# A change to a kernel

A Trainium2 kernel in Tile. Each change is traced through the code before it is run; then its result is given, and at the end why.

## The inputs

From the reference program:

~~~python
D_MODEL = 2048
BATCH = 1
SEQ = 512
DEPTH = 1
CHUNK = 64
PLE_DIM = 256
EPS = 1e-6
A_HEADS = 8
A_HEAD_DIM = 128
A_WIDTH = A_HEADS * A_HEAD_DIM
IDX_HEADS = 16
IDX_DIM = 64
TOPK_MAX = 256
R_HEADS = 8
R_KEY_DIM = 128
R_VAL_DIM = 128
R_WIDTH = R_HEADS * R_VAL_DIM
ROPE_BASE = 10000.0
N_BUCKETS = 32
MAX_DISTANCE = 128
SPLITS = (A_WIDTH, A_WIDTH, A_WIDTH, A_WIDTH,
          IDX_HEADS * IDX_DIM, IDX_DIM, IDX_HEADS,
          R_HEADS * R_KEY_DIM, R_HEADS * R_KEY_DIM,
          R_WIDTH, R_WIDTH,
          D_MODEL, D_MODEL)
IN_WIDTH = int(sum(SPLITS))
SPLIT_POINTS = tuple(int(s) for s in np.cumsum(SPLITS)[:-1])
kernel_name = 'hybrid_dsa_retention_gated_block'
_drawn_inputs = setup_inputs
def setup_inputs(seed: int = 0) -> dict:
    key = jax.random.key(seed)
    ks = jax.random.split(key, 14)
    f32 = jnp.float32
    x = jax.random.normal(ks[0], (BATCH, SEQ, D_MODEL), f32)
    p = jax.random.normal(ks[1], (DEPTH, BATCH, SEQ, PLE_DIM), f32)
    offsets = jax.random.randint(ks[2], (BATCH, 1), 0, 64) * CHUNK
    positions = (offsets + jnp.arange(SEQ)[None, :]).astype(jnp.int32)
    w_in = jax.random.normal(ks[3], (DEPTH, D_MODEL, IN_WIDTH), f32) * D_MODEL ** -0.5
    norm_gain = 1.0 + 0.02 * jax.random.normal(ks[4], (DEPTH, D_MODEL), f32)
    w_a_out = jax.random.normal(ks[5], (DEPTH, A_WIDTH, D_MODEL), f32) * A_WIDTH ** -0.5
    w_b_out = jax.random.normal(ks[6], (DEPTH, R_WIDTH, D_MODEL), f32) * R_WIDTH ** -0.5
    w_o = jax.random.normal(ks[7], (DEPTH, D_MODEL, D_MODEL), f32) * D_MODEL ** -0.5
    ret_gn_gain = 1.0 + 0.02 * jax.random.normal(ks[8], (DEPTH, R_WIDTH), f32)
    w_ple = jax.random.normal(ks[9], (DEPTH, PLE_DIM, D_MODEL), f32) * PLE_DIM ** -0.5
    w_ple_gate = jax.random.normal(ks[10], (DEPTH, D_MODEL, D_MODEL), f32) * D_MODEL ** -0.5
    rel_bias = 0.5 * jax.random.normal(ks[11], (N_BUCKETS, A_HEADS), f32)
    final_gain = 1.0 + 0.02 * jax.random.normal(ks[12], (D_MODEL,), f32)
    return {'x': x, 'p': p, 'positions': positions, 'w_in': w_in, 'norm_gain': norm_gain,
            'w_a_out': w_a_out, 'w_b_out': w_b_out, 'w_o': w_o, 'ret_gn_gain': ret_gn_gain,
            'w_ple': w_ple, 'w_ple_gate': w_ple_gate, 'rel_bias': rel_bias,
            'final_gain': final_gain}
def setup_inputs(seed=0):
    import zlib
    import numpy as np
    out = dict(_drawn_inputs(seed))
    spreads = {}
    factors = {'norm_gain': 4.383, 'ret_gn_gain': 8.0, 'rel_bias': 3.247, 'final_gain': 2.908}
    for name, (base, spread) in spreads.items():
        noise = np.random.default_rng([zlib.crc32(name.encode()), seed]).standard_normal(out[name].shape)
        drawn = base * np.exp(spread * noise) if base else spread * noise
        out[name] = __import__('jax').numpy.asarray(drawn.astype(out[name].dtype))
    for name, factor in factors.items():
        out[name] = (out[name] * factor).astype(out[name].dtype)
    return out
~~~

## The kernel

This version passes the check below. Parts that the changes do not touch are left out, as marked.

~~~python
import collections
import contextlib
import heapq
import math
import concourse.bass as bass
import concourse.tile as tile
from concourse import mybir
from concourse.expressions import RuntimeValue
F32 = mybir.dt.float32
F32R = mybir.dt.float32r
BF = mybir.dt.bfloat16
F16 = mybir.dt.float16
# ... lines 13 to 16 left out
L = 512
# ... lines 18 to 20 left out
NT = L // 128
# ... lines 22 to 33 left out
    fast = False
# ... lines 35 to 39 left out
    fast = True
# ... lines 41 to 53 left out
def block_kernel(tc, flag, cfg, xT, pT, posb, posq, w_in, w_v, w_r0, w_r1, w_ik, w_a, w_b, w_o, w_ple, w_gate,
# ... lines 55 to 57 left out
    fast = cfg.fast
    un_x, un_a, un_m, un_r, un_p = (1.0 / (cfg.w * v) for v in (cfg.x, cfg.a, cfg.m, cfg.r, cfg.p))
    with contextlib.ExitStack() as ctx:
        cp = ctx.enter_context(tc.tile_pool(name="consts", bufs=1))
        up = ctx.enter_context(tc.tile_pool(name="slots", bufs=cfg.u_bufs))
# ... lines 63 to 76 left out
        def P(name):
            return pp.tile([128, L], F32, name=name, tag="p")
# ... lines 79 to 83 left out
        def tok(t):
            return slice(128 * t, 128 * t + 128)
# ... lines 86 to 91 left out
        columns = [0]
        def column(n=1):
            c = slice(columns[0], columns[0] + n)
# ... lines 95 to 115 left out
        state = {"raw": 0, "split": 0, "rate": BG_RATE, "hold": False, "owed": False, "banks": False, "turn": False}
        in_raws, in_big, added = set(), set(), set()
        def raw(src, k0, nk, cols, plus=None):
            raws.append((src, k0, nk, cols, plus))
            return len(raws) - 1
        def block(src, chunks, cols=128):
            ids, k0 = [], 0
            for nk in chunks:
                ids.append(len(units))
                units.append((raw(src, k0, nk, cols), None, nk, cols))
                k0 += nk
            return ids
        def block_pair(s1, s2):
# ... lines 129 to 132 left out
            for r, plus in ((t, b11), (w11, b12), (w21, None), (w22, None), (t, w21), (t, None), (w11, None)):
                units.append((r, plus, 8, 128))
            return list(range(first, first + 7))
        def block_wide_pair(s1, s2):
# ... lines 137 to 142 left out
            for r, plus in ((t, (s1, 0)), (w11, None), (w21, None), (w22, None), (t, (s1, 8)), (t, None), (s, None)):
                units.extend((r[n], plus and (plus[0], plus[1] + k), 2, 512) for n, k in enumerate(ks))
# ... lines 145 to 147 left out
        def add_block(r, b):
            src, k0 = b
            _, _, nk, cols, _ = raws[r]
# ... lines 151 to 201 left out
        todo = collections.deque()
# ... lines 203 to 211 left out
        def step():
# ... lines 213 to 215 left out
            f = todo.popleft() if todo else None
# ... lines 217 to 222 left out
        def drain():
            while todo or soon:
# ... lines 225 to 227 left out
        def gemms(jobs, ahead=None, order=None, each=None, apart=0):
            pss = [P(j[4]) for j in jobs]
# ... lines 230 to 232 left out
            for s in order:
                if s < apart:
# ... lines 235 to 237 left out
                    for term in range(3):
                        for ps, seq, (_, w, parts, c, _) in zip(pss, seqs, jobs):
# ... lines 240 to 245 left out
                for ps, seq, (_, w, parts, c, _) in zip(pss, seqs, jobs):
# ... lines 247 to 259 left out
            return pss
        ALL = slice(0, L)
        def gemm(ids, parts, name, c=ALL, order=None, each=None):
            return gemms([(ids, slice(0, 128), parts, c, name)], order=order, each=each)[0]
        LO, HI = slice(0, 256), slice(256, 512)
        PRODUCTS = ("s3", "a11", "a12", "s4", "s2", "a22", "s1")
        RUNS = [(n, part) for part, ns in enumerate(((0, 1), (0, 1), (2, 3), (2, 3, 4), (4, 5), (5, 6), (6,)))
                for n in ns]
        RUNS = [(n, part % 2) for n, part in RUNS]
        SPLIT_AT = {0: 3, 2: 4, 3: 4, 4: 5, 7: 6, 8: 7, 10: 8, 12: 9}
        LOAD_AT = (0, 2, 4, 6, 8, 10, 12)
        def gemm_pair(ids, X, done, late=False, turned=False):
            p, v, q, r = (P("ps_" + n) for n in ("p", "v", "q", "r"))
# ... lines 273 to 307 left out
            banks = (v, p, q, r, p, v, p)
            runs = [(n, part, range(8)) for n, part in RUNS]
            if late:
                runs[0:4] = [(n, part, ks) for ks in (range(7), (7,)) for n, part, _ in runs[0:4]]
            ended = [0] * 7
            count = 0
            for at, (n, part, ks) in enumerate(runs):
                at = max(at - 4, 0) if late else at
                i, o = ids[n], banks[n]
# ... lines 317 to 320 left out
                if waiting and state["banks"] and 4 <= at <= 9:
# ... lines 322 to 324 left out
                for k in ks:
# ... lines 326 to 328 left out
                    for j, (co, src) in enumerate(moving):
# ... lines 330 to 336 left out
        def combos(lo, hi, name, keep=None, by=1.0, checked=False):
# ... lines 338 to 348 left out
            def sums(k):
# ... lines 350 to 355 left out
            def one(k, i):
# ... lines 357 to 359 left out
                elif i == 1:
                    sums(k)
# ... lines 362 to 400 left out
        u_rv = [block(w, (2,) * 8, n) for w, n in zip((w_r0, w_r1), RV)]
        u_av = block_wide_pair(w_v[0], w_v[1])
        u_r, u_g = [], []
        for h in range(NH):
            u_r.append(block_pair(col(RQ, h), col(RK, h)))
            for n in (2 * h, 2 * h + 1):
                g, m = ((GB, 2 * n), (GA, 2 * n - 16))[n >= 8]
                u_g.append(block_pair(col(g, m), col(g, m + 1)))
# ... lines 409 to 432 left out
        for k in range(KT):
            if k in (1, 2, 3, 4, 5, 7, 9, 11, 13, 15):
                load_to(state["raw"] + 1)
            if k < 10:
                t = U("xk")
                sp.dma_start(t, xT[:, k, :])
                xs.append(t)
# ... lines 440 to 461 left out
        ps_w = P("ps_warm")
# ... lines 463 to 465 left out
        def x_split(k):
# ... lines 467 to 470 left out
            hparts.append((h, l))
        def rstd_nat(name, ts=range(NT)):
            ps = P("ps_ms")
            for t in ts:
                pe.matmul(ps[:, t:t + 1], acc[0][:, tok(t)], ones[:, 0:1], start=True, stop=True)
            r = cp.tile([128, NT], F32, name=name)
            c = slice(ts[0], ts[-1] + 1)
# ... lines 478 to 480 left out
        def bcast(r, name, ts=range(NT)):
            ps = P("ps_bc")
            n = slice(ts[0], ts[-1] + 1)
# ... lines 484 to 486 left out
            for t in ts:
                for i, v in enumerate((rh, rl)):
                    pe.matmul(ps[:, tok(t)], v[:, t:t + 1].to_broadcast([128, 128]), identr, start=(i == 0), stop=(i == 1))
            o = U(name)
            c = slice(128 * ts[0], 128 * ts[-1] + 128)
# ... lines 492 to 503 left out
        for k in range(2, KT):
            todo.append(lambda k=k: x_split(k))
            if k == 2:
                todo.extend([None] * 3)
            else:
                todo.extend([None, None if k % 2 else lambda k=k: rms_acc(xs[k // 2 - 2], k // 2 - 2)] + [None] * (k < 6))
        for k in range(6, KT):
            todo.extend([lambda k=k: rms_acc(xs[k], k), None])
        ps_ikw, *ps_iqs = gemms([(u_ik, slice(0, 128), hparts, ALL, "ps_ikw")]
                                 + [(u_ik, slice(a, a + 128), hparts, slice(128, L), "ps_iq") for a in (128, 256, 384)], 2, apart=1)
        def iq_split(ps):
            if fast:
# ... lines 516 to 519 left out
                for l, h, o, i in ((ta, ta, slice(64, 128), slice(0, 64)), (tz, tz, slice(0, 64), slice(64, 128))):
# ... lines 521 to 530 left out
        R = {}
        kraw = U("kraw")
        act.activation(kraw, ps_ikw, AF.Copy, scale=un_x)
        ix = [iq_split(ps) for ps in ps_iqs[0:2]] + [[]]
        later(12, lambda i=ix[2]: i.extend(iq_split(ps_iqs[2])))
        def f_sum():
            dve.tensor_add(acc[0], acc[0], acc[1])
        def f_rnat():
            R["nat"] = rstd_nat("r_nat")
            acc[0] = acc[1] = None
            r2w = cp.tile([128, NT], F32, name="r2w")
            dve.tensor_mul(r2w, R["nat"], R["nat"])
            dve.tensor_scalar(r2w, r2w, 2.0 ** -5, None, op0=OP.mult)
            R["r2w"] = r2w
            if fast:
                R["natx"] = cp.tile([128, NT], F32, name="natx")
                dve.tensor_scalar(R["natx"], R["nat"], un_x, None, op0=OP.mult)
                rms = column(NT)
                dve.reciprocal(rms, R["nat"])
                dve.tensor_scalar(rms, rms, 64.0, None, op0=OP.mult)
                dve.tensor_scalar(column(NT), R["nat"], 4.0, None, op0=OP.mult)
                dve.tensor_copy(column(KT), ng)
                dve.tensor_scalar(gn, gn, cfg.a, None, op0=OP.mult)
            else:
                R["natx"] = R["nat"]
        wq = cp.tile([128, NT, 16], F32, name="wq")
        def f_keys1():
            ps = P("ps_kn")
            for t in range(NT):
                pe.transpose(ps[:, tok(t)], kraw[:, tok(t)], ident)
# ... lines 561 to 563 left out
            for t in range(NT):
                c = slice(128 * t, 128 * t + 64)
                dve.tensor_scalar(kn[:, c], ps[:, c], R["nat"][:, t:t + 1], None, op0=OP.mult)
                dve.tensor_scalar(wq[:, t, :], ps[:, 128 * t + 64:128 * t + 80], R["r2w"][:, t:t + 1], None,
# ... lines 568 to 570 left out
            R["pkn"] = ps
# ... lines 572 to 574 left out
            R["k"] = kn, kmv, krs
        def f_keys2():
            kn, kmv, krs = R["k"]
            kd = U("kd")
            for t in range(NT):
                c = slice(128 * t, 128 * t + 64)
# ... lines 581 to 583 left out
            R["kd"] = kd
        def f_values():
            v = U("rvx")
            for t in range(NT):
                act.activation(v[:, 48 * t:48 * t + 48], R["pkn"][:, 128 * t + 80:128 * t + 128], AF.Copy,
                               scale=R["nat"][:, t:t + 1])
# ... lines 590 to 595 left out
        def f_keys3():
            ps = P("ps_kT")
            for t in range(NT):
                pe.transpose(ps[:, tok(t)], R["kd"][:, tok(t)], ident)
            if fast:
                ikh, ikl = pair(U("ik"))
                act.activation(ikh, ps, AF.Copy, scale=INDEX_K)
                low_part(ikl, ps, ikh, INDEX_K, True)
            else:
                ikh = U("ikh", F32R)
                ikl = U("ikl", F32R)
                act.activation(ikh, ps, AF.Copy)
                dve.tensor_sub(ikl, ps, ikh.bitcast(F32))
            R["ik"] = ikh, ikl
        relf = U("relf")
        thr = cp.tile([128, 128], F32, name="thr")
        d2 = cp.tile([128, 2, 32], F16, name="d2")
        d_back = cp.tile([128, 1], F32, name="d_back")
        def f_bcast():
            R["b"] = bcast(R["nat"], "r_b")[0]
        def f_pos():
            rel_i = U("rel_i", I32)
            pool.tensor_tensor(rel_i, pos_i, pos_i[:, 0:1].to_broadcast([128, L]), op=OP.subtract)
            dve.tensor_copy(relf, rel_i)
            pool.tensor_tensor(posq_i, posq_i, pos_i[:, 0:1].to_broadcast([128, 128]), op=OP.subtract)
            dve.tensor_copy(thr, posq_i)
            dve.tensor_scalar(thr, thr, tb[:, 64:65], -1.0, op0=OP.add, op1=OP.mult)
            dl = R["dl"] = cp.tile([128, 32], F32, name="dl")
            dve.scalar_tensor_tensor(dl, tb[:, 32:64], tb[:, 65:66], tb[:, 0:32], op0=OP.mult, op1=OP.add)
            da = U("da")[:, 0:32]
            dve.scalar_tensor_tensor(da, dl, -1.0, dl, op0=OP.mult, op1=OP.max)
            d8 = R["d8"] = S("d8", 8)
            dve.max(d8, da)
        def f_table1():
            R["pd"] = P("ps_d")
            pe.matmul(R["pd"][:, 0:128], R["d8"][:, 0:1].to_broadcast([128, 128]), ident, start=True, stop=True)
        def f_table2():
            d8, dl = R["d8"], R["dl"]
            dve.max(d8, R["pd"][:, 0:128])
            e = cp.tile([128, 1], F32, name="d_exp")
            dve.tensor_scalar(e.bitcast(I32), d8[:, 0:1].bitcast(I32), 0x7F800000, None, op0=OP.bitwise_and)
            dve.tensor_scalar(e, e, 2.0 ** -100, None, op0=OP.max)
            up_to = cp.tile([128, 1], F32, name="d_up")
            dve.tensor_scalar(up_to.bitcast(I32), e.bitcast(I32), -1.0, 268.0 * 2 ** 23, op0=OP.mult, op1=OP.add)
            dve.tensor_scalar(d_back.bitcast(I32), e.bitcast(I32), 1.0, (-5.0 if fast else -15.0) * 2 ** 23, op0=OP.mult, op1=OP.add)
            if fast:
                dve.tensor_copy(column(), e)
            dve.tensor_scalar(dl, dl, up_to, None, op0=OP.mult)
            dve.tensor_copy(d2[:, 0, :], dl)
            dve.tensor_sub(dl, dl, d2[:, 0, :])
            dve.tensor_copy(d2[:, 1, :], dl)
        def f_rope1():
            ang = U("ang")
            dve.tensor_copy(ang, pos_i)
            dve.tensor_scalar(ang, ang, invf, None, op0=OP.mult)
            kk = U("kk")
            dve.tensor_scalar(kk, ang, TWO_PI_INV, ROUND, op0=OP.mult, op1=OP.add)
            dve.tensor_scalar(kk, kk, ROUND, None, op0=OP.subtract)
            R["ang"], R["kk"] = ang, kk
        def f_turns(i):
            ang = R["ang"]
            for c in (PI_A, PI_B, PI_C, PI_D)[2 * i:2 * i + 2]:
                dve.scalar_tensor_tensor(ang, R["kk"], -c, ang, op0=OP.mult, op1=OP.add)
            if i:
                dve.tensor_scalar(ang, ang, PI_CLAMP, -PI_CLAMP, op0=OP.min, op1=OP.max)
        def f_rope2():
            ang = R["ang"]
            st = U("st")
            act.activation(st, ang, AF.Sin)
            dve.scalar_tensor_tensor(ang, ang, -1.0, ang, op0=OP.mult, op1=OP.max)
            ct = U("ct")
            act.activation(ct, ang, AF.Sin, scale=-1.0, bias=halfpi)
            dve.tensor_scalar(st[0:64, :], st[0:64, :], -un_x, None, op0=OP.mult)
            if fast:
                dve.tensor_scalar(st[64:128, :], st[64:128, :], un_x, None, op0=OP.mult)
                dve.tensor_scalar(ct, ct, un_x, None, op0=OP.mult)
            R["ct"], R["st"] = ct, st
        rd = dp.tile([2, NT, 128, L], F32, name="rd")
        act.activation(identr, ident, AF.Copy)
        N3 = [None] * 3
        todo.extend(N3 * 2 + [f_sum] + N3 * 3 + [f_rnat] + N3 * 3 + [f_bcast, None, f_keys1] + N3 * 3 + [f_keys2] + N3 * 2 + [f_keys3] + N3 + [f_values] + N3)
        later(80, f_pos)
        later(88, f_table1)
        later(92, f_table2)
        later(96, f_rope1)
# ... lines 681 to 693 stand in the diff
                R["isc"] = B("isc")
            a = R["isc"][:, IOFF[t]:IOFF[t] + ln]
            if n == 0:
# ... lines 697 to 705 stand in the diff
        x_away = [(n, k) for k in range(cfg.x_away) for n in PRODUCTS[4:]]
        hd = dp.tile([len(x_away), 128, L], F32, name="hd") if x_away else None
        x_at = {nk: hd[i] for i, nk in enumerate(x_away)}
        xn = {}
        def xn_load(k):
            for i in (k, k + 8):
                xn[i] = U("xn")
                sp.dma_start(xn[i], xT[:, i, :])
        def xn_norm(k):
            for i in (k, k + 8):
                dve.scalar_tensor_tensor(xn[i], xn[i], ng[:, i:i + 1], R["b"], op0=OP.mult, op1=OP.mult)
        Xh, h_step = combos(lambda k: xn[k], lambda k: xn[k + 8], "h", lambda n, k: x_at.get((n, k)))
        def x_steps(k):
            load = [lambda: xn_load(k + 1)] if k < 7 else []
            return load + [lambda: xn_norm(k)] + [lambda i=i: h_step(k, i) for i in range(X_STEPS)]
        for m in range(3):
            index_tile(m, ix[m])
        for m in range(3, 8):
            ix = iq_split(gemm(u_iq[m], hparts, "ps_iq", slice(128, L)))
            index_tile(m, ix)
        mneg = cp.tile([128, 1280], BF, name="mneg")
        def f_masks():
            for t in range(1, NT):
                o = IOFF[t] + 128 * t + 64
                dve.memset(R["isc"][0:64, o:o + 64], -3.2e38)
            dve.memset(mneg[:, 0:128], 0.0)
            dve.memset(mneg[0:64, 64:128], NEG)
        todo.append(f_masks)
        state["rate"] = BG_RATES[0]
        def topk_round(t, last):
            a = R["isc"][:, IOFF[t]:IOFF[t] + 128 * (t + 1)]
            m8 = S("m8", 8)
            dve.max(m8, a)
            dve.match_replace(out=a, in_to_replace=m8, in_values=a, imm_value=-3.39e38)
            if last:
                dve.tensor_scalar(mneg[:, TOFF[t]:TOFF[t] + 128 * (t + 1)], a, -3.3e38, NEG,
                                  op0=OP.is_gt, op1=OP.mult)
        scr = dp.tile([NH, 128, 1280], F32, name="scr")
        bias_e = {}
        def bias_mask(b, i, big):
            t, gs = b
            ln = 128 * (t + 1)
            per = 1024 // ln
            if i == 0:
                if big:
                    t2 = bp.tile([128, 2560], F16, name="mk", tag="b")
                    bias_e[b] = [t2[:, 0:1024], t2[:, 1024:2048]]
                else:
                    bias_e[b] = []
            if i % per == 0 and not big:
                bias_e[b].append(up.tile([128, 1024], F16, name="mk2", tag="u"))
            q = 4 * gs[i // 4] + i % 4
            act.activation(bias_e[b][i // per][:, ln * (i % per):ln * (i % per + 1)], relf[:, :ln], AF.Sign,
                           bias=thr[:, q:q + 1])
        def bias_mm(b):
            t, gs = b
            ln = 128 * (t + 1)
            mk = bias_e.pop(b)
            per = 1024 // ln
            ps = P("ps_bias")
            for n in range(len(gs)):
                for i in range(2):
                    for j in range(4):
                        m = 4 * n + j
                        pe.matmul(ps[32 * j:32 * j + 32, ln * n:ln * n + ln], d2[:, i, :], mk[m // per][:, ln * (m % per):ln * (m % per + 1)],
                                  start=(i == 0), stop=(i == 1), tile_position=(0, 32 * j))
            return ps
        def bias_out(b, ps):
            t, gs = b
            ln = 128 * (t + 1)
            e = U("bev")
            act.activation(e[:, :ln * len(gs)], ps[:, :ln * len(gs)], AF.Copy, scale=d_back)
            for n, g in enumerate(gs):
                dst = bass.AP(tensor=scr.tensor, offset=scr.offset + 16 * (g % 8) * 1280 + TOFF[t],
                              ap=[[1280, 16], [128 * 1280, NH], [1, ln]])
                later(14 + 4 * n, lambda dst=dst, n=n: pool.dma_start(out=dst, in_=e[:, ln * n:ln * n + ln]))
        def bias_banks(banks):
            for b, ps in [(b, bias_mm(b)) for b in banks]:
                bias_out(b, ps)
        def topk_halves(r, t):
            a = R["isc"][:, IOFF[t]:IOFF[t] + 128 * (t + 1)]
            m8 = []
            def largest():
                m8.append(S("m8", 8))
# ... lines 790 to 798 left out
        for r in range(16):
            for t in range(1, NT):
                f = lambda r=r, t=t: topk_round(t, r == 15)
                halves[f] = topk_halves(r, t)
                rounds.append(f)
        bg.append(lambda: xn_load(0))
        for k in range(8):
            bg.extend(x_steps(k))
        bg.extend([lambda: None] * 3)
        bg.extend(rounds)
        n_behind = [-len(bg)]
        if not fast:
            bg.append(lambda: state.update(rate=BG_RATES[3]))
        banks = [(t, tuple(range(8 * t + g, 8 * t + g + n))) for t, n in reversed(tuple(enumerate((4, 2, 1, 1))))
                 for g in range(0, 8, n)]
        for n in range(0, len(banks), 4):
            run = banks[n:n + 4]
            bg.extend([lambda b=b, i=i, j=j: bias_mask(b, i, j > 1 and not fast) for j, b in enumerate(run)
                       for i in range(4 * len(b[1]))])
            bg.append(lambda run=run: waiting.append(run))
# ... lines 819 to 835 left out
        def values(ids, n, each=lambda s: None):
            pss = [P("ps_vn") for _ in range(NT)]
            seq = ksteps(ids)
            for s, (i, k) in enumerate(seq):
# ... lines 840 to 844 left out
                for t in range(NT):
                    o = pss[t][:, 0:n]
                    pe.matmul(o, a[:, tok(t)], h[:, k], start=(s == 0), stop=False)
                    pe.matmul(o, a[:, tok(t)], l[:, k], start=False, stop=False)
                    pe.matmul(o, b[:, tok(t)], h[:, k], start=False, stop=(s == KT - 1))
                    step()
                each(s)
            return pss
        def normal(ps, t, n):
            v = U("rv")
            act.activation(v[:, 0:n], ps[:, 0:n], AF.Copy, scale=R["natx"][:, t:t + 1])
# ... lines 856 to 858 left out
        def retention(h):
            hc = slice(128 * (h % 4), 128 * (h % 4) + 128)
# ... lines 861 to 865 left out
            ct, st = R["ct"], R["st"]
# ... lines 867 to 886 left out
            def scores():
                ps = E["ps"] = P("ps_rs")
                for t in range(NT):
                    pe.matmul(ps[:, tok(t)], E[1][:, tok(t)], E[0][:, tok(t)], start=True, stop=True)
            def decay():
                at = E["at"] = U("at")
                dve.tensor_mul(at.rearrange("p (t q) -> p t q", t=NT), E["ps"].rearrange("p (t q) -> p t q", t=NT),
                               dect[:, None, 0:128].to_broadcast([128, NT, 128]))
            def keys(i):
                if i == 0:
                    ps = E["pk"] = P("ps_t")
                    for t in range(3):
                        pe.transpose(ps[:, tok(t)], E[1][:, tok(t)], ident)
# ... lines 900 to 902 left out
            def states(i):
                if i == 0:
                    ps = E["ps"] = P("ps_kv")
                    for t in range(3):
                        pe.matmul(ps[:, tok(t)], E["kn"][:, tok(t)], rv[:, tok(t)], start=True, stop=True)
# ... lines 908 to 910 left out
                else:
                    for t in (1, 2):
                        dve.scalar_tensor_tensor(E["s"][:, tok(t)], E["s"][:, tok(t - 1)], g128, E["ps"][:, tok(t)],
                                                 op0=OP.mult, op1=OP.add)
            def values_out(t):
                if t == 0:
                    E["py"] = P("ps_y")
                    E["st"] = S("gst", 24)
                    E["mv"] = S("gmv", 8)
                o = E["py"][:, tok(t)]
                pe.matmul(o, E["at"][:, tok(t)], rv[:, tok(t)], start=True, stop=(t == 0))
                if t:
                    pe.matmul(o, E["qt"][:, tok(t - 1)], E["s"][:, tok(t - 1)], start=False, stop=True)
            def norm():
                st, mv, py = E["st"], E["mv"], E["py"]
                for t in range(NT):
                    dve.bn_stats(st[:, 6 * t:6 * t + 6], py[:, tok(t)])
# ... lines 928 to 933 left out
            def scale():
                mv, rs = E["mv"], E["rs"]
                yn = U("yn")
                for t in range(NT):
                    dve.tensor_scalar(yn[:, tok(t)], E["py"][:, tok(t)], mv[:, 2 * t:2 * t + 1], rs[:, t:t + 1],
# ... lines 939 to 950 left out
            steps += [(n, lambda i=i: states(i)) for i, n in enumerate((42, 44, 46))]
# ... lines 952 to 961 left out
        for i in range(2):
# ... lines 963 to 967 left out
            for t, ps in enumerate(values(u_rv[i], RV[i], each)):
# ... lines 969 to 997 left out
        def values_pair(ids):
            banks = {}
            E = {}
            def copy(n, b):
                E[n] = [U(n) for _ in range(2)]
                for j in range(2):
                    act.activation(E[n][j], banks[b][j], AF.Copy)
            def out(f, b, n, i, half, at=(0, 0), *rest):
                for j in range(2):
                    later(at[j], lambda j=j: value_out(i, 2 * half + j, f, banks[b][j], E[n][j], *(rest or ((2, 3, 10),))))
            def last():
                copy("e3", "p")
                for f, b, n, half, at in ((dve.tensor_sub, "p", "pv", 1, (2, 6)), (dve.tensor_add, "r", "e3", 0, (10, 16))):
                    for j in range(2):
                        low = LAST_LOWS[2 * half + j] - at[j]
                        later(at[j], lambda f=f, b=b, n=n, half=half, j=j, low=low: value_out(
                            1, 2 * half + j, f, banks[b][j], E[n][j], (6, low, low + 13) if fast else (6, 9, 22), True))
# ... lines 1015 to 1022 left out
            for n, b in enumerate("vpqrpvp"):
                if b not in banks:
                    banks[b] = [P("ps_v" + b) for _ in range(2)]
                seq = ksteps(ids[n])
                for s, (i, k) in enumerate(seq):
# ... lines 1028 to 1033 left out
                    for j in range(2):
                        a, c = x[:, tok(j)], x[:, tok(2 + j)]
                        o = banks[b][j]
# ... lines 1037 to 1051 left out
        def gate_pair(ids, finish):
            if state["banks"]:
# ... lines 1054 to 1070 left out
        if fast:
            while len(bg) > n_behind[0]:
                late_rounds.extend(halves[bg.popleft()])
# ... lines 1074 to 1089 left out
        state["banks"] = True
        for n, u in enumerate(u_rz):
# ... lines 1092 to 1118 left out
        def attention_head(h):
            hc = slice(128 * (h % 4), 128 * (h % 4) + 128)
            E = {}
            mx = S("mx", 4)
            sums = S("sums", 4)
# ... lines 1124 to 1133 left out
            def values_load(i):
                if h % 4 == 0:
# ... lines 1136 to 1138 left out
                    av.append(t)
                    sp.dma_start(t.bitcast(F32) if i < 6 and not fast else t, vd[h // 4, i])
                if fast and i == NT - 1:
                    E["v"] = tuple(zip(*(pair(t) for t in av)))
# ... lines 1143 to 1146 left out
            def logits(t):
                ln = 128 * (t + 1)
                ps = P("ps_l")
                if t or fast:
                    three(ps[:, :ln], E["aqs"], E["aks"], tok(t), slice(0, ln))
                else:
                    pe.matmul(ps[:, :ln], E["aq"][:, tok(t)], E["ak"][:, 0:ln], start=True, stop=True)
                lg = E["bm"][:, TOFF[t]:TOFF[t] + ln]
                dve.tensor_tensor_reduce(out=lg, in0=ps[:, :ln], in1=lg, scale=1.0, scalar=-3e38,
                                         op0=OP.add, op1=OP.max, accum_out=mx[:, t:t + 1])
            def exps():
# ... lines 1158 to 1160 left out
                for t in range(NT):
                    lg = E["bm"][:, TOFF[t]:TOFF[t] + 128 * (t + 1)]
                    act.activation(lg, lg, AF.Exp, bias=nm[:, t:t + 1], scale=by, accum_out=sums[:, t:t + 1])
            def normalize():
                ri = S("ri", 4)
                dve.reciprocal(ri, sums)
# ... lines 1167 to 1169 left out
            def turn(i):
                ps = E["pt", i] = P("ps_pt")
                js = [(0, t) for t in range(4)] if i == 0 else [(1, 1), (1, 2), (1, 3), (3, 3)] if i == 1 \
                    else [(2, 2), (2, 3)]
                for n, (j, t) in enumerate(js):
                    pe.transpose(ps[:, tok(n)], E["bm"][:, TOFF[t] + 128 * j:TOFF[t] + 128 * j + 128], ident)
# ... lines 1176 to 1191 left out
            def low(i):
                n = (512, 384, 256)[i]
                c = slice(JOFF[i], JOFF[i] + n)
# ... lines 1195 to 1203 left out
            def outs(n):
                if n == 0:
                    E["po"] = P("ps_o")
# ... lines 1207 to 1219 left out
            def gate(i):
# ... lines 1221 to 1225 left out
                else:
                    aparts.append(split(E["z"], "a", gain=cfg.a))
            steps = [(-18, loads)] + [(-5, lambda: parts("aq")), (-4, lambda: parts("ak"))] * (not fast) + [(1, mask)]
            steps += [(2 * i, lambda i=i: values_load(i)) for i in range(NT if fast else 7)]
            steps += [(n, lambda t=t: logits(t)) for t, n in enumerate((6, 7, 8, 9))]
            steps += [(10, exps), (13, normalize), (15, lambda: gate(0))]
            steps += [(19, lambda i=i: turn(i)) for i in range(3)]
            steps += [(n, lambda i=i: high(i)) for i, n in enumerate((20, 20, 21))]
            steps += [(n, lambda i=i: low(i)) for i, n in enumerate((21, 21, 22))]
            steps += [(n, lambda i=i: outs(i)) for i, n in enumerate((25, 25, 27, 27))]
# ... lines 1236 to 1238 left out
        def b_load(h):
            t = U("bk")
            sp.dma_start(t, bd[h])
            later(25, lambda: bparts.append(split(t, "b", 1, gn[:, h:h + 1])))
        for n in range(NH // 2):
            if n == NH // 2 - 1:
                while bg or waiting:
                    bg.popleft()() if bg else bias_banks(waiting.popleft())
                todo.extend([late_round] * len(late_rounds))
# ... lines 1248 to 1253 left out
        def gate_load(m):
            if m < 16:
                gates.append(U("sg"))
# ... lines 1257 to 1272 left out
        for m in PAIRED:
# ... lines 1274 to 1281 left out
            if m >= 8:
                todo.extend([lambda k=m - 8, i=i: x_step(k, i) for i in (1, 0, 2, 3)])
# ... lines 1284 to 1288 left out
        for m in range(8):
# ... lines 1290 to 1303 left out
            if m == 7:
                todo.extend([None] * 24)
                for k in range(2):
                    t = U("pk")
                    sp.dma_start(t, pT[:, k, :])
                    todo.append(lambda t=t: pparts.append(split(t, "p", 1, gain=cfg.p)))
                todo.extend([None] * 20)
            gemm_pair(u_d[m], Xm, done, late=(m == 0))
        R_ORDER = [k + 8 * i for i in range(2) for k in range(7)] + [7, 15]
        todo.extend([lambda k=k: r_split(k) for k in R_ORDER])
# ... lines 1314 to 1316 left out
        for n, k in enumerate(SUM_ORDER):
            for i, at in ((0, 0), (2, 2), (3, 5)):
                later(18 + 8 * n + at, lambda k=k, i=i: r_sums(k, i))
        for m in range(MF):
# ... lines 1321 to 1325 left out
            ps = P("ps_pw")
# ... lines 1327 to 1337 left out
        A, C3 = slice(0, 384), slice(384, 512)
        ypair = {}
        BOTH = slice(0, 2 * L)
# ... lines 1341 to 1352 left out
        def finish_pair(n, s):
# ... lines 1354 to 1369 left out
            def sums():
# ... lines 1371 to 1376 left out
            for i, f in zip(at, (mul, own, add, squares, lambda: gains(0), lambda: gains(1), sums)):
# ... lines 1378 to 1401 left out
        for n, u in enumerate(u_ep):
# ... lines 1403 to 1423 left out
        def b_rms():
            ps = P("ps_mb")
            pe.matmul(ps[:, 0:1], acc[0][:, C3], ones[:, 0:1], start=True, stop=True)
            dve.tensor_scalar(r3[:, 2:3], ps[:, 0:1], 1.0 / D, EPS, op0=OP.mult, op1=OP.add)
        def turn_r():
            ps = P("ps_rn")
            for j in range(4):
                pe.transpose(ps[:, tok(j)], (rt if fast else ys)[MF + j][:, C3], ident)
            act.activation(rn, ps, AF.Copy)
        N2 = [None] * 2
        todo.extend(N2 + [lambda k=k: p_load(k) for k in range(2)])
        for m in range(6):
            todo.extend([lambda m=m: y_load(m)] + N2)
        todo.extend([None] * 6 + [b_sum])
        for m in (6, 8, 10):
            todo.extend(N2 + [lambda m=m: y_load(m)])
        todo.extend([lambda j=j: residual(MF + j) for j in range(4)])
        todo.extend([None] * 4 + [b_rms, None, None, turn_r])
        def wide(ids, parts, pss, ms, natural):
            seq = ksteps(ids)
            for s, (i, k) in enumerate(seq):
# ... lines 1445 to 1451 left out
                for ps, j in zip(pss, ms):
# ... lines 1453 to 1456 left out
                    else:
                        pe.matmul(ps[:, A], h[:, k, tok(j)], a, start=first, stop=False)
                        pe.matmul(ps[:, A], h[:, k, tok(j)], b, start=False, stop=False)
                        pe.matmul(ps[:, A], l[:, k, tok(j)], a, start=False, stop=last)
# ... lines 1461 to 1481 left out
        def judge2():
            F["pe"] = [P("ps_e") for _ in range(2)]
            for ps, c in zip(F["pe"], (slice(0, L), slice(L, STATS))):
# ... lines 1485 to 1494 left out
        pgs = [P("ps_pg") for _ in range(4)]
# ... lines 1496 to 1498 left out
        sg = [U("sg") for _ in range(4)]
        for j in range(4):
            act.activation(sg[j][:, A], pgs[j][:, A], AF.Sigmoid, scale=un_r)
        def sq_add(j):
            dve.tensor_add(acc[0][:, A], acc[0][:, A], sg[j][:, A])
        for j in range(4):
            pw = P("ps_pw")
            wide(u_t[1], pparts, [pw], [j], False)
            y = ys[MF + j]
            mul_scaled(sg[j][:, A], pw[:, A], sg[j][:, A], un_p)
            (pool if j == 1 else dve).tensor_add(y[:, A], (rt[MF + j] if fast else y)[:, A], sg[j][:, A])
            act.activation(sg[j][:, A], y[:, A], AF.Square)
            if j == 1:
                sq_add(0)
            if j == 2 and fast:
                judge2()
        for j in range(1, 4):
            sq_add(j)
        for j in range(4):
            y = ys[MF + j]
            act.activation(y[:, A], y[:, A], AF.Copy, scale=fg[:, MF + j:MF + j + 1])
        if fast:
            registers = nc.alloc_registers("flag")
            later(15, lambda: load_flag(ET.DVE, ET.Activation, ET.Pool, ET.SP))
        todo.extend([None] * 6 + [a_rms, judge3 if fast else None, None, a_bc])
        todo.extend([lambda m=m: (a_out(m), a_out(m + 1)) for m in range(0, 16, 2)])
        pg, pw = P("ps_tg"), [P("ps_tw") for _ in range(2)]
        wide(u_t[0], rparts, [pg], [0], True)
        s = U("sg")
        act.activation(s, pg, AF.Sigmoid, scale=un_r)
        act.activation(wact[:, 0:1], ones[:, 0:1], AF.Sqrt)
        seq = ksteps(u_t[1])
        split_to(len(units))
        for c, o in zip((LO, HI), pw):
            for n, (i, k) in enumerate(seq):
                h, l = loaded[i]
                a, b = pparts[n][0][:, C3], pparts[n][1][:, C3]
                pe.matmul(o[:, LO], a, h[:, k, c], start=(n == 0), stop=False)
                pe.matmul(o[:, LO], a, l[:, k, c], start=False, stop=False)
                pe.matmul(o[:, LO], b, h[:, k, c], start=False, stop=(n == 1))
                step()
        drain()
        pns = [P("ps_yn") for _ in range(MF // 4)]
        for m in range(MF):
            pe.transpose(pns[m // 4][:, tok(m % 4)], ys[m][:, C3], ident)
        if fast:
            load_flag(ET.PE)
        sq = U("sq")
        for i, c in enumerate((LO, HI)):
            mul_scaled(s[:, c], pw[i][:, LO], s[:, c], un_p)
            dve.tensor_add(s[:, c], s[:, c], rn[:, c])
            act.activation(sq[:, c], s[:, c], AF.Square, accum_out=r3[:, i:i + 1])
        e = r3[:, 2:3]
        dve.scalar_tensor_tensor(e, r3[:, 0:1], 1.0 / D, e, op0=OP.mult, op1=OP.add)
        rms, rl = cp.tile([128, 1], F32, name="rms"), cp.tile([128, 1], F32, name="rl")
        act.activation(rms, r3[:, 1:2], AF.Sqrt, scale=1.0 / D, bias=e)
        sf = U("sf")
        dve.tensor_mul(sf, s, fgn)
        dve.reciprocal(rl, rms)
        for c in (LO, HI):
            act.activation(sf[:, c], sf[:, c], AF.Copy, scale=rl)
        sp.dma_start(out_b[:, MF * 128:], sf)
        for q in range(MF // 4):
            o = U("yo")
            if q == 1:
                act.activation(o, pns[q], AF.Copy, scale=rl)
            else:
                dve.tensor_scalar(o, pns[q], rl, None, op0=OP.mult)
            (sp, act, act)[q].dma_start(out_b[:, L * q:L * q + L], o)
        if fast:
            return RuntimeValue.of_register_unchecked(registers, min_val=0, max_val=1)
RV = 480, 496
MF = 12
ME = 4
DONE_AT = (1, 2, 3, 6, 7, 8, 9), (3, 5, 8, 25, 31, 34, 36), (3, 5, 8, 18, 20, 21, 23)
SUM_ORDER = (0, 1, 2, 3, 5, 6, 7, 4)
IN_RAWS = 2
AHEAD = 3
LOADS = 5
BG_RATE = 4
BG_RATES = (2, 5, 40, 7, 6)
ADD_LAG = 24
X_BACK = (4, 6, 8, 10, 12, 14, 22, 24, 26, 28, 30, 32)
# ... lines 1582 to 1587 stand in the diff
ROUNDS_AT = 19, 44
ROUNDS_IN_HEAD = 15, 44, 106, 106
QK_LOW = 5, 9
THR = [None, -90, -63, -45, -31, -22, -15, -11, -7, -6, -5, -4, -3, -2, -1, 0,
       1, 2, 3, 4, 5, 6, 7, 8, 12, 16, 23, 32, 46, 64, 91]
ROW = [15, 14, 13, 12, 11, 10, 9, 8, 7, 6, 5, 4, 3, 2, 1, 0,
       17, 18, 19, 20, 21, 22, 23, 24, 25, 26, 27, 28, 29, 30, 31]
def _layout(x, p, positions, w_in, norm_gain, w_a_out, w_b_out, w_o, ret_gn_gain,
            w_ple, w_ple_gate, rel_bias, final_gain):
    import numpy as np
    f32 = np.float32
    def tiles(w, c=128):
        k, n = w.shape
        return np.ascontiguousarray(w.reshape(k // 128, 128, n // c, c).transpose(2, 1, 0, 3))
    def chans(v):
        return v.reshape(-1, 128).T
    w = np.asarray(w_in)[0]
    o = {}
    o["xT"] = np.ascontiguousarray(np.asarray(x)[0].T.reshape(KT, 128, L).transpose(1, 0, 2))
    o["pT"] = np.ascontiguousarray(np.asarray(p)[0, 0].T.reshape(2, 128, L).transpose(1, 0, 2))
    pos = np.asarray(positions)[0]
    o["posb"] = np.ascontiguousarray(np.broadcast_to(pos[None, :], (128, L)))
    o["posq"] = np.ascontiguousarray(np.repeat(pos.reshape(128, 4).T, 32, axis=0))
    o["w_in"] = np.concatenate([tiles(w[:, a:b]) for a, b in
                                ((0, 2048), (3072, 5120), (5200, 7248), (8272, 13392))])
    o["w_v"] = tiles(w[:, 2048:3072], 512)
    rv = w[:, 7248:8272].reshape(D, 2, 512)
    for i in range(2):
        o[f"w_r{i}"] = tiles(rv[:, i, :RV[i]], RV[i])[0]
    o["w_ik"] = np.ascontiguousarray(
        np.concatenate([w[:, 5120:5200], rv[:, 0, RV[0]:], rv[:, 1, RV[1]:], w[:, 4096:4480]],
                       axis=1).reshape(KT, 128, 512).transpose(1, 0, 2))
    o["w_a"] = tiles(np.asarray(w_a_out)[0])
    o["w_b"] = tiles(np.asarray(w_b_out)[0])
    o["w_o"] = tiles(np.asarray(w_o)[0])
    o["w_ple"] = np.ascontiguousarray(
        np.asarray(w_ple)[0].reshape(2, 128, 16, 128).transpose(1, 2, 0, 3).reshape(128, 32, 128))
    o["w_gate"] = tiles(np.asarray(w_ple_gate)[0])
    o["w_gt"] = tiles(np.asarray(w_ple_gate)[0][:, 1536:], 512)
    o["w_pt"] = tiles(np.asarray(w_ple)[0][:, 1536:], 512)
    o["fgb"] = np.ascontiguousarray(np.broadcast_to(np.asarray(final_gain)[None, 1536:], (128, 512)))
    tab = np.asarray(rel_bias)
    t = np.zeros((128, 66), f32)
    for q in range(4):
        for b in range(31):
            t[32 * q + b, 8 * q:8 * q + 8] = tab[ROW[b]]
            t[32 * q + b, 32 + 8 * q:40 + 8 * q] = tab[ROW[b - 1]]
        t[32 * q:32 * q + 32, 64] = [-1e9] + [i - 0.5 for i in THR[1:]] + [1e9]
        t[32 * q:32 * q + 32, 65] = [1.0] + [-1.0] * 31
    o["tab"] = t
    o["gains"] = np.ascontiguousarray(np.concatenate(
        [chans(np.asarray(norm_gain)[0]), chans(np.asarray(final_gain)), chans(np.asarray(ret_gn_gain)[0])], axis=1))
    c = np.zeros((128, 130), f32)
    c[:, :128] = np.eye(128)
    c[:, 128] = np.tile((10000.0 ** (-np.arange(64) / 64.0)).astype(f32), 2)
    c[:, 129] = math.pi / 2
    o["cst"] = c
    s = np.arange(128)[:, None]
    q = np.arange(128)[None, :]
    dec = np.zeros((128, NH, 257))
    for h in range(NH):
        g = math.log(1.0 - 2.0 ** (-5.0 - h))
        dec[:, h, :128] = np.where(q // 64 >= s // 64, np.exp(g * np.abs(q - s)), 0.0) * 128.0 ** -0.5
        dec[:, h, 128:256] = np.exp(g * (q + 1.0))
        dec[:, h, 256] = np.exp(g * (127.0 - s[:, 0])) * 128.0 ** -0.5
    o["dec"] = dec.astype(f32)
    return o
OUTS = {"y": (128, MF, 384), "ya": (128, 16 - MF, 384), "yb": (128, D)}
def _assemble(y, ya, yb):
    import numpy as np
    def rows(t):
        return t.transpose(2, 1, 0).reshape(t.shape[2], -1)
    return np.concatenate([np.concatenate([rows(y), rows(ya)], axis=1), yb])[None]
def kernel(**inputs):
    import numpy as np
    import concourse.bacc as bacc
    from concourse.bass_utils import run_bass_kernel_spmd
    arrays = _layout(**inputs)
    nc = bacc.Bacc("TRN2", target_bir_lowering=False, num_devices=1, dynamic_dma_scratch_size=1024)
    args = [nc.dram_tensor(n, a.shape, mybir.dt.from_np(a.dtype), kind="ExternalInput").ap()
            for n, a in arrays.items()]
    for n, shape in OUTS.items():
        args.append(nc.dram_tensor(n, shape, F32, kind="ExternalOutput").ap())
# ... lines 1671 to 1678 left out
~~~

## The check

Each version is built for the chip and then run in the instruction-level simulator with its race detector on. The run must end, and the outputs must be finite and agree with the reference within bounds. A version can fail by a data race, a semaphore race, a deadlock, NaN or inf, wrong values, a read of memory that it has not written, or a refusal by the build. The simulator fills memory that was never written with NaN and refuses most reads of bytes that still belong to an earlier tile. Tile gives a tile its slot at its first write; tiles of one tag take their slots in the order in which the code first writes them, while other ready work may be reordered; a deadlock over slots is found when the kernel is built.

## Change 1, to the kernel above

~~~diff
--- before.py
+++ after.py
@@ -681,13 +681,14 @@
         later(104, lambda: f_turns(0))
         later(112, lambda: f_turns(1))
         later(120, f_rope2)
-        def index_score(n, lhsT, t):
+        def index_mm(ps, n, lhsT, t):
             ikh, ikl = R["ik"]
             ln = 128 * (t + 1)
-            ps = P("ps_is")
             q = lhsT[:, tok(t)]
             pe.matmul(ps[:, :ln], q, ikh[:, :ln], start=True, stop=False)
             pe.matmul(ps[:, :ln], q, ikl[:, :ln], start=False, stop=True)
+        def index_sum(ps, n, t):
+            ln = 128 * (t + 1)
             rl = U("relu")
             act.activation(rl[:, :ln], ps[:, :ln], AF.Relu)
             if n == 0 and t == 1:
@@ -697,9 +698,33 @@
                 dve.tensor_scalar(a, rl[:, :ln], wq[:, t, n:n + 1], None, op0=OP.mult)
             else:
                 dve.scalar_tensor_tensor(a, rl[:, :ln], wq[:, t, n:n + 1], a, op0=OP.mult, op1=OP.add)
+        def index_score(n, lhsT, t):
+            ps = P("ps_is")
+            index_mm(ps, n, lhsT, t)
+            index_sum(ps, n, t)
+        def index_rows(banks, m, ix, ts):
+            ikh, ikl = R["ik"]
+            for t in ts:
+                ln = 128 * (t + 1)
+                pss = banks[t] = [P("ps_is") for _ in range(2)]
+                for i, (rows, k) in enumerate(((0, ikh), (1, ikh), (0, ikl))):
+                    for s in range(2):
+                        r = slice(64, 128) if rows != s else slice(0, 64)
+                        pe.matmul(pss[s][:, :ln], ix[s][r, tok(t)], k[r, :ln], start=(i == 0), stop=(i == 2))
         def index_tile(m, ix):
             if m > 1:
-                todo.extend(N3)
+                todo.extend(N3[fast:])
+            if fast:
+                banks = {}
+                runs = BATCHES[m]
+                rows = [lambda ts=ts: index_rows(banks, m, ix, ts) for ts in runs]
+                todo.append(rows[0])
+                for n, ts in enumerate(runs):
+                    sums = [lambda s=s, t=t: index_sum(banks[t][s], 2 * m + s, t) for t in ts for s in range(2)]
+                    if n + 1 < len(runs):
+                        sums[-1] = lambda f=sums[-1], g=rows[n + 1]: (f(), g())
+                    todo.extend(sums)
+                return
             for s in range(2):
                 for t in range(1, NT):
                     todo.append(lambda s=s, t=t: index_score(2 * m + s, ix[s], t))
@@ -1582,6 +1607,7 @@
 HEAD = 13
 WARM = 11
 MANUAL = True
+BATCHES = [((1,), (2, 3))] * 3 + [((1, 2, 3),)] * 4 + [((1,), (2, 3))]
 LAST_LOWS = 44, 100, 15, 22
 QUERIES = 18
 ROTATE_AT = (0, 3, 5, 7), (8, 9, 11, 13)
~~~

### Trace

1. Hunks in order.
   - Hunk 1 splits `index_score` into `index_mm(ps, n, lhsT, t)` (two K=128 matmuls) and `index_sum(ps, n, t)` (ACT Relu to an `up` tile, then DVE into `R["isc"]`).
   - Hunk 2 rebuilds `index_score`. It adds `index_rows`, with two tag "p" PSUM tiles per t and six K=64 matmuls. It also adds a fast branch in `index_tile`, using `N3[fast:]` and `BATCHES[m]`.
   - Hunk 3 adds `BATCHES`, eight entries.

2. Names. `index_tile` runs for m = 0..7, and `BATCHES` has 3 + 4 + 1 = 8 entries. Each entry covers t = 1, 2, 3 once. `N3[True:]` slices a list with a bool and gives two Nones. The lambdas bind `ts`, `s`, `t`, `f` and `g` as defaults. `banks`, `m` and `ix` are locals of one `index_tile` call, so the rebinding of `ix` in the outer loop does not reach them. For m = 2 the list is the empty one that `later(12, ...)` fills. The lambda reads it only when run, as the old lambda did at call time for `ikh` but not for `ix[s]`, so the new form is the more tolerant one.

3. Does `R["isc"]` exist before its first use? For m=0 the first run is `(1,)`, and its first sum is s=0, t=1, so n=0. That meets `if n == 0 and t == 1` and allocates. For each t, n=0 writes `a` with `tensor_scalar` before n=1 adds. For m=0 the following t=2 and t=3 likewise start with s=0. Nothing unwritten is accumulated.

4. Arithmetic. In `iq_split` the printed tuples are `(ta, ta, slice(64, 128), slice(0, 64))` and `(tz, tz, slice(0, 64), slice(64, 128))`. The body is left out. The names point to low parts at `o` taken from high rows `i`: ta = [h0; l0], tz = [l1; h1].
   - i=0 with rows=0: s=0 takes 0:64 (h0) and s=1 takes 64:128 (h1), times ikh.
   - i=1 with rows=1: s=0 takes 64:128 (l0) and s=1 takes 0:64 (l1), times ikh.
   - i=2 repeats the high rows, times ikl.

   The sum is h·kh + l·kh + h·kl; only l·kl is dropped. The key rows must be duplicated across both halves, which the old K=128 product already needed. Values hold at the printed level.

5. Operand legality. `ix[s][r, tok(t)]` and `k[r, :ln]` share start partition 0 or 64 with K=64. The Trainium skill's tensor page wants the row position to match the operands' start partitions at 0/32/64/96, and both do. Output width is 256, 384 or 512 fp32, at most one bank. No `tile_position` is passed; whether the builder infers it is not printed.

6. Slots: can the eight banks be exhausted by open tiles? PSUM has eight banks and every "p" tile takes one; the pool's `bufs` line is left out.
   - For m=3..6, one `index_rows` call opens 6. These and the other tiles open then can exceed eight, so PE may have to wait for the Relus that free banks.
   - For m=7 the batches open 2, then 4. The second is issued by `(f(), g())`, after `f` has read the last bank of the first. With four `ps_vn` banks open in `values`, the sum is 8.
   - For m=0..2 it is at most 4 plus the gemm, `ps_d` and the third `ps_iq`.

   Readers of the index banks are ACT Relus queued right behind, needing nothing from later PE work. No cycle appears.

7. Accumulation groups. Two groups are open at once, but each tile is its own bank, so `start=True` on `pss[1]` does not clear bits of `pss[0]`. For one bank, i=0 starts and i=2 stops. Fine on the bits.

8. Row tiles. Name the banks A = pss[0] and B = pss[1]. The PE stream for t=1 is A from rows 0:64, B from rows 64:128, A from rows 64:128, B from rows 0:64, A from rows 0:64, B from rows 64:128. Each bank is thus written by both row tiles: A by row tile 0, then 64, then 0. Before the change every index matmul had K=128, so this is a new kind of access. What orders A's first write against its second?

9. The PSUM page of the Trainium skill says that different row tiles may not access one PSUM bank at the same time, that the ISA does not restrict it, and that software must synchronise them; two such writes into one bank and quadrant raise the collision error. All of these outputs cover 128 PSUM partitions, hence the same quadrants. Tile gives two PE instructions queue order only and names row tiles into one bank as the exception it does not cover. No semaphore stands between the i=0 and i=1 matmuls of one bank.

10. Counter-argument. Between A(row 0) and A(row 64) sits B(row 64), which occupies the same rows as A's second write. The tensor page gives matmuls as monotone in start and in end. If so, A(row 64) streams only after B(row 64) has streamed, which ends no sooner than A(row 0). On timing the overlap is then small or none. It is an argument from pipeline behaviour rather than an ordering edge, and B(row 64) followed by B(row 0) rests on the same chain through A(row 64). A detector that holds row tiles as separate writers to a bank has no wait to accept here.

11. The remaining places. The Relu on `ps[:, :ln]` reads only after the bank's last matmul through Tile's dependency. The `U("relu")` count per tile is unchanged at six. `index_mm` and `index_score` stay for the slow path with the same matmuls, and taking `P("ps_is")` first does not change its first write.

12. Weighing. Names, values, first writes and slots close. The one open fault is different row tiles writing one bank with queue order alone, present from the first `index_rows` call and repeated for every t. The forecast is a PSUM bank conflict reported as a race. The doubt is whether the in-order chain of step 10 is accepted as an order.

Verdict before the run: it fails with a data race (chance of passing: 45 in 100).

### Result

The version failed with a data race.

~~~text
PsumBankConflict: PSUM bank conflict (core 0): PE WRITE(ps_is_870) and the earlier PE WRITE(ps_is_870) both use PSUM bank 4, partitions 0-31, and nothing orders them: the earlier instruction is PE instruction #764 and engine PE is only synchronized with PE instructions through #714. PSUM collision: two Tensor Engine matmuls from different row tiles (stationary operands at SBUF partitions 0 and 64, tiling mode 64x128) write the same PSUM bank quadrant (partitions 0-127 and 0-127) without ordering. The PE array runs different row tiles of one tiling mode concurrently; on trn2 this is NRT error 1004 (PSUM_COLLISION) at 4 or more fp32 columns per matmul and silently wrong sums at 1-2 columns.
Prior Instruction I-872 :  PE Matmult wait:S[Activation_49]>=64 out=[dt.float32@ps_is_870_set:[[512, 128], [1, 256]]] in=[dt.float16@ik_826_set:[[1024, 64], [1, 256]], dt.float16@taz_529_set+128:[[1024, 64], [1, 128]]] start_tensor_calc=True stop_tensor_calc=False tile_size=(64, 128) tile_position=(0, 0) ldweights=False 
Current Instruction I-874 :  PE Matmult out=[dt.float32@ps_is_870_set:[[512, 128], [1, 256]]] in=[dt.float16@ik_826_set+65536:[[1024, 64], [1, 256]], dt.float16@taz_529_set+65664:[[1024, 64], [1, 128]]] start_tensor_calc=False stop_tensor_calc=False tile_size=(64, 128) tile_position=(64, 0) ldweights=False 
~~~

## Trying a fix

Steps 8 and 9 found this: I-872 (position (0, 0)) and I-874 (position (64, 0)) both write ps_is_870 in bank 4, with PE synchronized only through #714. A repair must keep each bank to one row tile; one K=128 product over `ikh` covers both its terms.

~~~diff
--- before.py
+++ after.py
@@ -708,8 +708,8 @@
                 ln = 128 * (t + 1)
                 pss = banks[t] = [P("ps_is") for _ in range(2)]
-                for i, (rows, k) in enumerate(((0, ikh), (1, ikh), (0, ikl))):
+                for i, k in enumerate((ikh, ikl)):
                     for s in range(2):
-                        r = slice(64, 128) if rows != s else slice(0, 64)
-                        pe.matmul(pss[s][:, :ln], ix[s][r, tok(t)], k[r, :ln], start=(i == 0), stop=(i == 2))
+                        r = slice(64 * s, 64 * s + 64) if i else slice(0, 128)
+                        pe.matmul(pss[s][:, :ln], ix[s][r, tok(t)], k[r, :ln], start=(i == 0), stop=(i == 1))
         def index_tile(m, ix):
             if m > 1:
~~~

Each bank now gets one full-height write and one K=64 write, so no bank is written by two row tiles of mode 64x128. The sum keeps h·kh, l·kh and h·kl, and the slot count does not change. The main risk is the second bank, where a 128-row write precedes one at row 64: the detector may also want order across tiling modes. The message names one mode, which favours a pass. Chance of passing: 84 in 100.

The patched version passed the check.

The pass confirms that the checker accepts a K=128 write followed by a K=64 write into one bank. It was not run on a chip. The patch cures the fault: no bank has two row tiles of mode 64x128. It gives up two of the three K=64 pairings per t for two full-height matmuls; l·kl stays dropped. "A repair must keep each bank to one row tile" is too strong: a wait between the writes would order them too.

## Why change 1 failed

The rule is in the message and in the Trainium skill's PSUM page: different row tiles of one tiling mode may not write one bank and quadrant unordered. The old `index_score` was protected because both its matmuls used all 128 rows, so it had no second row tile. By that page such writes harm a chip too where they overlap; whether this exact sequence overlaps is not run.

The trace in hindsight. The forecast was right. Steps 8 and 9 decided it, and the row order they give for bank A recounts correctly.

Step 2 is false in "but not for `ix[s]`" and "the more tolerant one": the old lambda bound only `s` and `t` and also evaluated `ix[s]` when called.

Step 5's doubt is settled: the builder derived positions (0, 0) and (64, 0). Step 10's doubt is settled for the checker, which accepts no order from the intervening matmul; the chip's timing stays not run.

Step 4 rested on the left-out body of `iq_split`; the patched version passed the value check with the same three terms, which bears that reading out. Step 6 rested on the left-out pool size and on guessed overlaps of other banks. The patched version opens the same banks and was built without a deadlock, so its conclusion holds, though its exact counts stay unproven.

To carry over. When matmuls use only part of the array's rows, list the stationary start partition of every write to each PSUM bank and quadrant. Writes there from different row tiles of one tiling mode can collide, and queue order alone does not order them: keep each bank and quadrant to one row tile per tiling mode, or put a wait or an explicit drain between the writes.
